# A change to a kernel

A Trainium2 kernel in raw Bass. Each change is traced through the code before it is run; then its result is given, and at the end why.

## The inputs

From the reference program:

~~~python
D_MODEL = 1024
BATCH = 1
SEQ = 256
DEPTH = 1
NORM_EPS = 1e-5
ATT_HEAD_DIM = 128
ATT_HEADS_PER_GROUP = 4
DILATED_GROUPS = ((128, 1), (512, 4), (2048, 16))
N_ATT_GROUPS = len(DILATED_GROUPS)
N_ATT_HEADS = N_ATT_GROUPS * ATT_HEADS_PER_GROUP
ATT_OUT_WIDTH = ATT_HEADS_PER_GROUP * ATT_HEAD_DIM
REL_BUCKETS = 32
REL_MAX_DIST = 2048
RET_HEADS = 4
RET_DK = 128
RET_DV = 256
RET_CHUNK = 128
ROPE_BASE = 10000.0
PROJ_SPLITS = (
    N_ATT_HEADS * ATT_HEAD_DIM, N_ATT_HEADS * ATT_HEAD_DIM, N_ATT_HEADS * ATT_HEAD_DIM,
    RET_HEADS * RET_DK, RET_HEADS * RET_DK,
    RET_HEADS * RET_DV, RET_HEADS * RET_DV,
    D_MODEL, D_MODEL,
)
PROJ_WIDTH = sum(PROJ_SPLITS)
PROJ_OFFSETS = tuple(int(v) for v in np.cumsum(PROJ_SPLITS)[:-1])
N_EXPERTS = 32
TOP_K = 4
D_EXPERT = 1024
SWIGLU_LIMIT = 7.0
SWIGLU_ALPHA = 1.702
MOE_BLOCK = 256
kernel_name = "hybrid_dilated_retention_moe_block"
_drawn_inputs = setup_inputs
def setup_inputs(seed: int = 0) -> dict:
    key = jax.random.key(seed)
    ks = jax.random.split(key, 16)
    D = D_MODEL
    nrm = jax.random.normal
    ret_w = RET_HEADS * RET_DV
    return {
        "x": nrm(ks[0], (BATCH, SEQ, D), jnp.float32),
        "norm_mix_g": 1.0 + 0.02 * nrm(ks[1], (DEPTH, D), jnp.float32),
        "w_in": nrm(ks[2], (DEPTH, D, PROJ_WIDTH), jnp.float32) * D ** -0.5,
        "rel_bias": 0.5 * nrm(ks[3], (REL_BUCKETS, N_ATT_HEADS), jnp.float32),
        "w_att_branch": nrm(ks[4], (DEPTH, ATT_OUT_WIDTH, D), jnp.float32) * ATT_OUT_WIDTH ** -0.5,
        "w_ret_branch": nrm(ks[5], (DEPTH, ret_w, D), jnp.float32) * ret_w ** -0.5,
        "w_out": nrm(ks[6], (DEPTH, D, D), jnp.float32) * D ** -0.5,
        "norm_ffn_g": 1.0 + 0.02 * nrm(ks[7], (DEPTH, D), jnp.float32),
        "w_router": nrm(ks[8], (DEPTH, D, N_EXPERTS), jnp.float32) * D ** -0.5,
        "b_router": 0.01 * nrm(ks[9], (DEPTH, N_EXPERTS), jnp.float32),
        "w1": nrm(ks[10], (DEPTH, N_EXPERTS, D, 2 * D_EXPERT), jnp.float32) * D ** -0.5,
        "b1": 0.01 * nrm(ks[11], (DEPTH, N_EXPERTS, 2 * D_EXPERT), jnp.float32),
        "w2": nrm(ks[12], (DEPTH, N_EXPERTS, D_EXPERT, D), jnp.float32) * D_EXPERT ** -0.5,
        "b2": 0.01 * nrm(ks[13], (DEPTH, N_EXPERTS, D), jnp.float32),
        "norm_final_g": 1.0 + 0.02 * nrm(ks[14], (D,), jnp.float32),
    }
def setup_inputs(seed=0):
    import zlib
    import numpy as np
    out = dict(_drawn_inputs(seed))
    spreads = {}
    factors = {'b1': 8.0, 'b2': 8.0, 'norm_final_g': 2.874}
    for name, (base, spread) in spreads.items():
        noise = np.random.default_rng([zlib.crc32(name.encode()), seed]).standard_normal(out[name].shape)
        drawn = base * np.exp(spread * noise) if base else spread * noise
        out[name] = jnp.asarray(drawn.astype(out[name].dtype))
    for name, factor in factors.items():
        out[name] = (out[name] * factor).astype(out[name].dtype)
    return out
~~~

## The kernel

This version passes the check below. Parts that the changes do not touch are left out, as marked.

~~~python
from contextlib import ExitStack
import numpy as np
import concourse.bass as bass
from concourse import mybir
ALU = mybir.AluOpType
ACT = mybir.ActivationFunctionType
AX = mybir.AxisListType
F32 = mybir.dt.float32
F32R = mybir.dt.float32r
BF16 = mybir.dt.bfloat16
I32 = mybir.dt.int32
U32 = mybir.dt.uint32
P = 128
D = 1024
T = 256
KC = D // P
TT = T // P
EPS = 1e-5
HALF = 512
SLOTS = 4
GROUPS = 3
N_ATT_HEADS = SLOTS * GROUPS
WINDOWS = ((128, 1), (512, 4), (2048, 16))
# ... lines 24 to 29 stand in the diff
TOP_K = 4
F = 1024
CAP = 64
# ... lines 33 to 40 left out
E_UNITS = W1_UNITS + W2_UNITS
# ... lines 42 to 45 left out
N_UNITS = N_EXP * E_UNITS
BIAS_ROWS = 3 * N_EXP
# ... lines 48 to 58 left out
def host_constants():
# ... lines 60 to 71 left out
    before = (p[:, None] < p[None, :]).astype(f)
# ... lines 73 to 76 left out
    lasting = np.concatenate([ident, before, ones, slot, own], axis=1)
    d = 255 - np.arange(384)
    exact = REL_BUCKETS // 2
    large = exact + (np.log(np.maximum(d, 1).astype(f) / f(exact)) / f(np.log(REL_MAX_DIST / exact))
                     * f(REL_BUCKETS - exact)).astype(np.int32)
    bucket = np.where(d < exact, np.maximum(d, 0), np.minimum(large, REL_BUCKETS - 1))
    onehot = (np.arange(REL_BUCKETS)[:, None] == bucket[None]).astype(f)
    mask = np.zeros((N_ATT_HEADS, 384), f)
    for g, (window, dilation) in enumerate(WINDOWS):
# ... lines 86 to 97 stand in the diff
        def sem(name):
            return ctx.enter_context(nc.semaphore(name))
        ps = ctx.enter_context(nc.psum_tensor("ps", [P, 8, HALF], F32))
        psf = ps[:, :, :].rearrange("p b n -> p (b n)")
        def bank(b, n=1):
            return psf[:, b * HALF:(b + n) * HALF]
# ... lines 104 to 111 left out
        A_W = sb("A_W", [P, 8192])
# ... lines 113 to 119 left out
        xb = sb("xb", [P, TT, D])
# ... lines 121 to 129 left out
        gain = sb("gain", [P, D])
        attT_lo = nc.alloc_sbuf_tensor_at("attT_lo", [P, SLOTS, T], F32R, offset=nc.sbuf_base - 4 * D)
        lasting = sb("lasting", [P, 5 * P])
        before_bf = sb("before_bf", [P, P], BF16)
        ones_bf = sb("ones_bf", [P, P], BF16)
# ... lines 135 to 141 stand in the diff
        bias_sb = sb("bias_sb", [P, 2 * F + D], BF16)
        ident = lasting[:, 0:P]
        slot_ids = lasting[:, 3 * P:4 * P]
        own = lasting[:, 4 * P:5 * P]
# ... lines 146 to 167 left out
        xT = [A_W[:, 5120 - 1024 * t:6144 - 1024 * t].rearrange("p (k q) -> p k q", k=KC) for t in range(TT)]
        junk = w2_flat[:, 0:D]
# ... lines 170 to 177 stand in the diff
        gates = route[:, 128:192].rearrange("p (t c) -> p t c", t=TT)
        s_one = route[:, 192:256].bitcast(BF16).rearrange("p (t s) -> p t s", t=TT)
        s_onef = route[:, 256:320]
        sel1 = route[:, 320:320 + CAP // 2].bitcast(BF16)
# ... lines 182 to 189 stand in the diff
        scale_rows = A_W[:, 4608:5120].rearrange("p (k s) -> p k s", k=KC)
        gl = A_W[:, 5120:5632]
        ul = A_W[:, 5632:6144]
        sg = A_W[:, 6144:6656]
# ... lines 194 to 201 left out
        last_y = A_W[:, 512:1024]
        last_sc = A_W[:, 1024:1024 + T]
        bias = bias_sb[0:BIAS_ROWS, :]
        bias_f = w2_flat[0:BIAS_ROWS, 4096:7168]
        mask_bf = sb("mask_bf", [P, TT, N_EXP], BF16)
# ... lines 207 to 216 left out
        ssum = small[:, 116:118]
        rs_rest = small[:, 118:120]
        rs_parts = small[:, 120:123].bitcast(BF16).rearrange("p (n t) -> p n t", n=3)
        warm = small[:, 140:141]
# ... lines 221 to 235 left out
        s_small = sem("router_loaded")
# ... lines 237 to 249 left out
        s_sq = sem("squares_summed")
        s_root = sem("roots_done")
# ... lines 252 to 288 left out
        s_wo = sem("w_out_done")
        s_x2 = sem("residual_ready")
        s_r2 = sem("residual_scales_ready")
# ... lines 292 to 295 left out
        s_lg = sem("logits_done")
        s_tk = sem("top_values_ready")
        s_tke = sem("gate_exps_done")
        s_mask = sem("routing_masks_ready")
# ... lines 300 to 303 left out
        s_rest_b = sem("bias_rests_ready")
        s_fin = sem("final_ready")
# ... lines 306 to 311 stand in the diff
        s_lo = sem("residual_low_parts")
        s_bf = sem("bf16_tables_ready")
        class Steps:
            def __init__(self, name):
# ... lines 316 to 329 left out
                self.ye = sem(f"{name}_y_stored")
# ... lines 331 to 333 left out
        main, extra = Steps("main"), Steps("extra")
        s_w2half = [sem(f"late_half_unit_loaded{n}") for n in range(6)]
        s_first = sem("first_tile_scattered")
        s_pair = [sem(f"ring_pair_loaded{j}") for j in range(RING // 2)]
        s_unit = [sem(f"w1_unit_of_first_or_last_or_extra_loaded{u}") for u in range(W1_UNITS)]
        s_used = sem("ring_units_used")
# ... lines 340 to 433 left out
        def x_part(part, t):
            return x_parts[:, (0, 1, 2, 4, 3, 5)[2 * part + t], :]
        HALVES = [(t, h, slice(h * HALF, (h + 1) * HALF)) for t in range(TT) for h in range(2)]
# ... lines 437 to 449 left out
        def _(sp):
# ... lines 451 to 536 left out
            for u in range(W1_UNITS):
                n = w1_number(N_EXP - 1, u)
                sp.wait_ge(s_used, freed_at(n))
                sp.dma_start(w1_tile(place(n)[0]), w1_source(N_EXP - 1, u)).then_inc(s_unit[u], 16)
            for n, (e, u) in enumerate(((N_EXP - 2, 0), (N_EXP - 2, 1), (N_EXP - 1, 0))):
                sp.wait_ge(s_used, freed_at(w2_number(e, u)))
# ... lines 543 to 546 left out
            sp.wait_ge(s_used, freed_at(N_UNITS - 1))
# ... lines 548 to 550 left out
            sp.wait_ge(s_lo, 2 * TT)
            sp.dma_start(gain[:, :], bass.AP(g_final.tensor, 0, [[0, P], [1, D]])).then_inc(s_gain, 16)
            sp.wait_ge(s_used, N_UNITS)
            sp.wait_ge(s_table, 1)
            n = sp.value_load(list_i[0:1, 0:1], min_val=0, max_val=MAX_EXTRA)
            with sp.If(n > 0):
                with sp.Fori(0, n) as i:
                    sp.wait_ge(s_scattered, i + N_EXP + 1)
                    e = sp.value_load(list_i[0:1, bass.ds(i + 32, 1)], min_val=0, max_val=N_EXP - 1)
                    for u in range(W1_UNITS):
                        sp.dma_start(w1_tile(w1_part(u)), w1_source(e, u)).then_inc(s_unit[u], 16)
# ... lines 562 to 568 stand in the diff
        def _(pool):
            pool.memset(ones_bf[:, :], 1.0).then_inc(s_const, 1)
            pool.memset(warm, 1.0).then_inc(s_const, 1)
            pool.memset(eps_col, EPS).then_inc(s_const, 1)
            pool.wait_ge(s_last, 16)
            pool.tensor_copy(before_bf[:, :], lasting[:, P:2 * P]).then_inc(s_bf, 1)
            pool.wait_ge(s_bload, 96)
            for c in range(3):
                cols = slice(c * D, (c + 1) * D)
                if c:
                    pool.wait_ge(s_bias, 4 * c)
                pool.tensor_copy(bias[:, cols], bias_f[:, cols]).then_inc(s_bias, 1)
                for part in (1, 2):
                    rows = slice(part * N_EXP, (part + 1) * N_EXP)
                    pool.wait_ge(s_bias, 4 * c + part)
                    pool.tensor_tensor(bias_f[rows, cols], bias_f[rows, cols], bias[rows, cols], ALU.subtract)\
                        .then_inc(s_rest_b, 1)
                    pool.wait_ge(s_rest_b, 3 * c + part)
                    pool.tensor_copy(bias[rows, cols], bias_f[rows, cols]).then_inc(s_bias, 1)
                rows = slice(2 * N_EXP, 3 * N_EXP)
                pool.wait_ge(s_bias, 4 * c + 3)
                pool.tensor_tensor(bias_f[rows, cols], bias_f[rows, cols], bias[rows, cols], ALU.subtract)\
                    .then_inc(s_rest_b, 1)
                pool.wait_ge(s_rest_b, 3 * c + 3)
                pool.tensor_copy(bias[rows, cols], bias_f[rows, cols]).then_inc(s_bias, 1)
# ... lines 594 to 600 stand in the diff
                pool.wait_ge(s_mid, m + 1)
                pool.tensor_tensor(x_part(2, t)[:, cols], rest[:, h], x_part(1, t)[:, cols], ALU.subtract)\
# ... lines 603 to 609 stand in the diff
            pool.tensor_tensor(rs_rest, rstd, rs_parts[:, 0, :], ALU.subtract).then_inc(s_rsp, 1)
            pool.wait_ge(s_rsp, 2)
# ... lines 612 to 617 stand in the diff
            rest_part(0)
            rest_part(1)
            low_part(2)
            low_part(3)
# ... lines 622 to 624 left out
            pool.memset(y_sb, 0.0).then_inc(main.ye, 1)
        @block.scalar
        def _(act):
            def store_projection(g):
                b = 2 * (g % 2)
                act.wait_ge(s_wu, UNITS * (g + 1))
                if g == 0:
                    act.activation(turned(A_QK[:, 0:1024]), rows_of(bank(b, 2)), ACT.Copy).then_inc(s_qk, 1)
                elif g < 8:
# ... lines 634 to 636 left out
                    act.activation(query_key_rows(g), low_sums, ACT.Copy).then_inc(s_qkl, 1)
                elif g < 11:
                    act.activation(vA[:, :, (g - 8) * HALF:(g - 7) * HALF], ps[:, b:b + 2, :], ACT.Copy).then_inc(s_proje, 1)
                elif g < 13:
                    act.activation(vR[:, :, (g - 11) * HALF:(g - 10) * HALF], ps[:, b:b + 2, :], ACT.Copy).then_inc(s_proje, 1)
                elif g < 15:
                    act.activation(gr[:, :, (g - 13) * HALF:(g - 12) * HALF], ps[:, b:b + 2, :], ACT.Silu).then_inc(s_proje, 1)
# ... lines 644 to 670 left out
            act.activation(rstd, ssq, ACT.Sqrt, bias=eps_col, scale=1.0 / D).then_inc(s_root, 1)
            def high_tokens(b):
                act.wait_ge(s_ht, b + 1)
                act.wait_ge(s_gcol, 1)
                for c in range(2 * b, 2 * b + 2):
                    last = act.activation(hT_hi[:, c, :], ps[:, 4 + b, (c % 2) * T:(c % 2 + 1) * T], ACT.Copy,
                                          scale=gmix_col[:, c:c + 1])
                last.then_inc(s_hte, 1)
            raw, hi, _ = unit_views(0)
            act.wait_ge(s_quarter[0], 16)
            act.activation(hi[:, 0, :], raw[:, 0, :], ACT.Copy).then_inc(s_w0, 1)
            act.wait_ge(s_ht, 1)
            act.wait_ge(s_gcol, 1)
            act.activation(hT_hi[:, 0, :], ps[:, 4, 0:T], ACT.Copy, scale=gmix_col[:, 0:1]).then_inc(s_w0, 1)
            act.activation(hi[:, 1, :], raw[:, 1, :], ACT.Copy).then_inc(s_wh, 1)
            act.activation(hT_hi[:, 1, :], ps[:, 4, T:2 * T], ACT.Copy, scale=gmix_col[:, 1:2]).then_inc(s_hte, 1)
            act.wait_ge(s_h, 1)
            act.activation(xn[:, 1, HALF:D], xb[:, 1, HALF:D], ACT.Copy, scale=rstd[:, 1:2]).then_inc(s_ha, 1)
# ... lines 689 to 695 left out
            act.dma_start(decay, c_decay.rearrange("p (h i) -> p h i", h=RH)).then_inc(s_decay, 16)
            act.dma_start(wr_sb[:, :, :].rearrange("p (u j) e -> p u j e", j=PAIR_ROWS),
# ... lines 698 to 704 stand in the diff
            store_and_split(1)
            act.wait_ge(s_tabd, 1)
# ... lines 707 to 709 left out
            act.dma_start(toep, bass.AP(scratch.tensor, 0, [[1, P], [384, N_ATT_HEADS], [1, T]])).then_inc(s_toep, 16)
            for g in range(3, 5):
                store_and_split(g)
            def exps(s):
                act.wait_ge(s_max, s + 1)
                act.activation(probs[:, s % 2, :, 0:P], probs[:, s % 2, :, 0:P], ACT.Exp,
                               bias=negmax[:, 2 * s:2 * s + 1], accum_out=denom[:, 2 * s:2 * s + 1]).then_inc(s_exp, 1)
                act.activation(probs[:, s % 2, :, P:384], probs[:, s % 2, :, P:384], ACT.Exp,
                               bias=negmax[:, 2 * s + 1:2 * s + 2],
                               accum_out=denom[:, 2 * s + 1:2 * s + 2]).then_inc(s_exp, 1)
            def store_pt(s):
                for g in range(GROUPS):
# ... lines 722 to 724 left out
                    act.activation(ptb[:, s % 2, g, :], ps[:, 4 + g, 0:384], ACT.Copy).then_inc(s_pte, 1)
# ... lines 726 to 746 left out
            def high_branch(r):
# ... lines 748 to 750 left out
                act.activation(hi, raw, ACT.Copy).then_inc(s_wh, 1)
            def high_out(k):
# ... lines 753 to 755 left out
                act.activation(hi, raw, ACT.Copy).then_inc(s_wh, 1)
# ... lines 757 to 775 left out
            def high_part(n):
                t, h, cols = HALVES[n]
                act.wait_ge(s_x2, n + 1)
                act.activation(x_part(0, t)[:, cols], x2[:, t, cols], ACT.Copy).then_inc(s_hi, 1)
            def root_mean_square(t):
                act.activation(bank(4, 2), x2[:, t, :], ACT.Square, accum_out=ssq2[:, t:t + 1]).then_inc(s_sq, 1)
                act.wait_ge(s_sq, TT + t + 1)
                act.activation(rstd[:, t:t + 1], ssq2[:, t:t + 1], ACT.Sqrt, bias=eps_col, scale=1.0 / D)\
                    .then_inc(s_root, 1)
            def middle_part(n):
                t, h, cols = HALVES[n]
                act.wait_ge(s_rest, (n + 2) % 4 + 1)
                act.activation(x_part(1, t)[:, cols], rest[:, h], ACT.Copy).then_inc(s_mid, 1)
            act.activation(warm, warm, ACT.Sqrt)
            high_part(0)
            high_part(1)
            for h in range(2):
                act.wait_ge(s_xt, h + 1)
                act.activation(xT[0][:, 4 * h:4 * h + 4, :].rearrange("p k q -> p (k q)"), bank(h), ACT.Copy)\
# ... lines 795 to 810 stand in the diff
                                   ACT.Copy).then_inc(s_res, 1)
            store_residual(0)
            def sigmoid(s, i):
                act.wait_ge(s.g, i + 1)
                act.activation(sg, gl, ACT.Sigmoid, scale=ALPHA).then_inc(s.sig, 1)
            def store_act(s, i):
                act.wait_ge(s.at, i + 1)
                act.activation(actT, bank(2), ACT.Copy).then_inc(s.ate, 1)
# ... lines 819 to 829 left out
            act.activation(warm, warm, ACT.Sigmoid)
            sigmoid(main, N_EXP - 1)
            act.wait_ge(main.at, N_EXP)
# ... lines 833 to 851 stand in the diff
                for c in range(KC):
                    for t in range(TT):
# ... lines 854 to 856 left out
                        mm.then_inc(done, 1)
            def keep_busy(count, n=P):
# ... lines 859 to 865 stand in the diff
            keep_busy(49, 72)
            def transpose_tokens(b):
# ... lines 868 to 876 left out
            def tokens_both(k):
                row = hT_both[:, k * T:(k + 1) * T]
                return bass.AP(row.tensor, row.offset, [row.ap[0], [hT_apart, 2], [1, T]])
            def project(g, behind_first_row=None):
# ... lines 881 to 887 left out
                for u in range(UNITS):
                    pe.wait_ge(s_wl, UNITS * g + u + 1)
                    for kk in range(2):
                        k = 2 * u + kk
                        first, last = k == 0, k == KC - 1
# ... lines 893 to 1047 left out
            def add_out(k, t, half):
                mh, ml = mergedT_hi[:, k, t * P:(t + 1) * P], mergedT_lo[:, k, t * P:(t + 1) * P]
                _, wh, wl = wout_views(k)
                cols = slice(half * HALF, (half + 1) * HALF)
# ... lines 1052 to 1062 left out
            def logits(t, ks):
                for k in ks:
                    rows = wr_sb[:, k, :].rearrange("p (a e) -> p a e", a=1).broadcast_to([P, 4, N_EXP])
                    mm = pe.matmul(ps[:, t, 0:P].rearrange("p (a e) -> p a e", a=4), xT[t][:, k, :], rows,
                                   start=(k == 0), stop=(k == KC - 1))
                return mm
            def fill(b, count):
                for _ in range(count):
                    pe.matmul(ps[:, b, P:2 * P], ones_bf[:, :], ones_bf[:, :], start=True, stop=True)
# ... lines 1072 to 1093 left out
            for t, stored in enumerate((s_xte, s_xte1)):
                pe.wait_ge(stored, 1)
                logits(t, range(4))
# ... lines 1097 to 1107 stand in the diff
            def gather_residual(ks):
# ... lines 1109 to 1121 stand in the diff
                        mm = pe.matmul(ps[:, 3, 0:CAP], rs_parts[:, part, t:t + 1].broadcast_to([P, P]), s_one[:, t, :],
                                       start=(part == 0 and t == 0), stop=(part == 2 and t == 1))
                return mm
            def gather(s, i, scaled=False):
# ... lines 1126 to 1128 left out
                for k in range(KC):
                    for part in range(3):
                        for t in range(TT):
                            mm = pe.matmul(ps[:, 2, k * CAP:(k + 1) * CAP], row_columns(x_part(part, t), k),
                                           s_one[:, t, :], start=(part == 0 and t == 0), stop=(part == 2 and t == 1))
# ... lines 1134 to 1140 stand in the diff
                                       s_one[:, 1, :], start=False, stop=(part == 2), skip_group_check=True)
                    if part == 0:
                        pe.wait_ge(s_rsp, 4)
                        for n in range(3):
                            scales = pe.matmul(ps[:, 3, 0:CAP], rs_parts[:, n, 1:2].broadcast_to([P, P]), s_one[:, 1, :],
# ... lines 1146 to 1176 left out
            def hidden(i, first, rounds, behind_first_unit):
                pe.wait_ge(main.x, i + 1)
                for u in range(W1_UNITS):
                    flat, landed, count = place(first + u)
# ... lines 1181 to 1219 left out
            def project_down(i, first, rounds=0):
                down_bias(main, i)
                for u in range(W2_UNITS):
                    flat, landed, count = place(first + u)
# ... lines 1224 to 1257 left out
            def down_last():
# ... lines 1259 to 1279 left out
                mm.then_inc(s_used, 1)
# ... lines 1281 to 1293 left out
            def scatter(s, i):
                pe.wait_ge(s.ye, i + 1)
                pe.wait_ge(s.swe, i + 1)
                for t in range(TT):
                    mm = scatter_tile(t, sc_w, y_sb)
# ... lines 1299 to 1312 stand in the diff
            hidden_first()
            def expert(i, k, rounds):
# ... lines 1315 to 1319 left out
                pe.wait_ge(main.ye, i + 1)
# ... lines 1321 to 1342 left out
        def _(dve):
            chain = [0]
            def link(ins):
                chain[0] += 1
                ins.then_inc(s_dve, 1)
                dve.wait_ge(s_dve, chain[0])
            def root_mean_square():
                dve.wait_ge(s_root, 1)
                link(dve.reciprocal(rstd, rstd))
# ... lines 1352 to 1358 left out
            def low_tokens(b):
                dve.wait_ge(s_hte, b + 1)
                for c in range(2 * b, 2 * b + 2):
                    last = dve.scalar_tensor_tensor(hT_lo[:, c, :], ps[:, 4 + b, (c % 2) * T:(c % 2 + 1) * T],
# ... lines 1363 to 1365 left out
            for b in range(2):
                for t in range(TT):
                    last = scale_tokens(t, slice(2 * b * P, 2 * (b + 1) * P))
# ... lines 1369 to 1459 left out
            for t in range(TT):
                dve.wait_ge(s_ro, t + 1)
                for h in range(RH):
                    last = dve.bn_stats(bns[:, 4 * t + h, :], ret_head(t, h))
            link(last)
            for n in range(8):
                last = dve.bn_aggr(mv[:, n, :], bns[:, n, :])
            link(last)
            dve.tensor_scalar(rrstd, mv[:, :, 1], EPS, None, ALU.add).then_inc(s_rv, 1)
# ... lines 1469 to 1473 left out
            for t in range(TT):
                for h in range(RH):
                    n = 4 * t + h
                    last = dve.tensor_scalar(gr[:, t, h * DV:(h + 1) * DV], gr[:, t, h * DV:(h + 1) * DV],
                                             rrstd[:, n:n + 1], None, ALU.mult)
                link(last)
                for h in range(RH):
                    n = 4 * t + h
                    last = dve.scalar_tensor_tensor(gr[:, t, h * DV:(h + 1) * DV], ret_head(t, h), mv[:, n, 0:1],
                                                    gr[:, t, h * DV:(h + 1) * DV], ALU.subtract, ALU.mult)
                last.then_inc(s_rg, 1)
                for u in range(2):
# ... lines 1486 to 1492 stand in the diff
                raw, hi, lo = branch_views(r)
                dve.wait_ge(s_wh, LAST_UNIT + r + 1)
# ... lines 1495 to 1499 left out
            def gate_att(h, b):
                cols = slice(h * HALF, (h + 1) * HALF)
                dve.wait_ge(s_proje, 9)
                dve.wait_ge(s_wu, BRANCH_DONE[2 * h])
                dve.tensor_tensor(gateA[:, :, cols], gateA[:, :, cols], ps[:, b:b + TT, :], ALU.mult).then_inc(s_atg, 1)
            def merge(h, b):
                cols = slice(h * HALF, (h + 1) * HALF)
# ... lines 1507 to 1510 left out
                dve.tensor_tensor(merged[:, h], gateA[:, :, cols], gateR[:, :, cols], ALU.add).then_inc(s_mg, 1)
# ... lines 1512 to 1543 left out
            def residual(t):
                dve.wait_ge(s_x[t], 32)
                for h in range(2):
                    dve.wait_ge(s_wo, t * (h + 1) + 1)
                    cols = slice(h * HALF, (h + 1) * HALF)
                    dve.tensor_tensor(in_row_pairs(x2[:, t, cols])[:, 0], by_row_pair(xb[:, t, cols])[:, 0],
                                      by_row_pair(bank(4 + 2 * t + h))[:, 0], ALU.add).then_inc(s_x2, 1)
            def residual_scale(t):
                dve.wait_ge(s_root, t + 2)
                dve.reciprocal(rstd[:, t:t + 1], rstd[:, t:t + 1]).then_inc(s_r2, 1)
                dve.wait_ge(s_r2, t + 1)
            residual(0)
            residual(1)
# ... lines 1557 to 1573 stand in the diff
                link(dve.scalar_tensor_tensor(posm[:, t, 0:N_EXP], ps[:, t, 256:288], 1.0, mask_bf[:, t, :],
                                              ALU.add, ALU.mult))
# ... lines 1576 to 1579 left out
            dve.tensor_scalar(s_onef, slot_ids[:, 0:CAP], posm[:, 0, 0:1], None, ALU.is_equal).then_inc(s_slots0, 1)
# ... lines 1581 to 1585 left out
            def slots(s, i, col):
                for t in range(TT):
                    last = dve.tensor_scalar(s_one[:, t, :], slot_ids[:, 0:CAP], posm[:, t, bass.ds(col, 1)], None,
                                             ALU.is_equal)
                last.then_inc(s.slots, 1)
            def choose_bias(tile, done, col):
                dve.tensor_scalar(tile[0:BIAS_ROWS, :], lasting[0:BIAS_ROWS, 2 * P:2 * P + CAP],
                                  own[0:BIAS_ROWS, bass.ds(col, 1)], None, ALU.mult).then_inc(done, 1)
            gain_of_row = g_col[:, :].rearrange("p (k a) -> p k a", a=1).broadcast_to([P, KC, CAP])
            def store_scales(s, i, scale):
                dve.wait_ge(s.gathered, i * 2 + 1)
                rows = ps[:, 3, 0:CAP].rearrange("p (a s) -> p a s", a=1).broadcast_to([P, KC, CAP])
                dve.tensor_tensor(scale, rows, gain_of_row, ALU.mult).then_inc(s.scales, 1)
            def store_x(s, i, scale):
                dve.wait_ge(s.scales, i + 1)
                dve.wait_ge(s.gathered, i * 2 + 2)
                dve.tensor_tensor(XT, bank(2).rearrange("p (k s) -> p k s", k=KC), scale, ALU.mult).then_inc(s.x, 1)
# ... lines 1603 to 1605 left out
            for n, rows in enumerate((slice(0, W1_ROWS), slice(W1_ROWS, KC))):
                count = rows.stop - rows.start
# ... lines 1608 to 1615 left out
                dve.tensor_tensor(XT_first[:, rows, :], bank(2).rearrange("p (k s) -> p k s", k=KC)[:, rows, :],
                                  scale_rows[:, rows, :], ALU.mult).then_inc(main.x if n else s_xfirst, 1)
            choose_bias(sel1, main.sel1, 0)
            choose_bias(sel2, main.sel2, 0)
            for b in range(1, 4):
                last = dve.tensor_scalar(posm[:, :, b * N_EXP:(b + 1) * N_EXP], posm[:, :, 0:N_EXP], -1.0 * b * CAP,
                                         None, ALU.add)
            link(last)
# ... lines 1624 to 1636 stand in the diff
            link(last)
            link(dve.tensor_reduce(lists[0:1, 64:65], keys, AX.X, ALU.add))
            link(dve.tensor_copy(list_i[0:1, 0:1], lists[0:1, 64:65]))
            link(dve.tensor_tensor(keys, keys, item_sb[:, :], ALU.mult))
            link(dve.max(lists[0:1, 64:72], keys))
# ... lines 1642 to 1646 left out
            for b in range(1, 4):
                last = dve.tensor_scalar(lists[0:1, 80:96] if b == 1 else lists[0:1, 96 + 16 * (b - 2):112 + 16 * (b - 2)],
# ... lines 1649 to 1654 left out
            def gated_slots(s, i, col, e):
                for t in range(TT):
                    last = dve.tensor_scalar(s_w[:, t, :], slot_ids, posm[:, t, bass.ds(col, 1)],
                                             gates[:, t, bass.ds(e, 1)], ALU.is_equal, ALU.mult)
                last.then_inc(s.wslots, 1)
            def hidden_done(i):
                dve.wait_ge(s_used, i * E_UNITS + 2 * W1_UNITS - E_UNITS)
# ... lines 1662 to 1687 left out
            dve.wait_ge(s_used, W1_UNITS - 1)
            choose_bias(sel1, main.sel1, 1)
            slots(main, 2, 2)
            dve.wait_ge(s_used, W1_UNITS)
# ... lines 1692 to 1709 left out
            down_done(N_EXP - 2)
            store_y(main, N_EXP - 2)
# ... lines 1712 to 1718 stand in the diff
                dve.wait_ge(main.sel1, N_EXP)
                dve.wait_ge(main.sel2, N_EXP)
                with dve.Fori(0, n) as i:
                    item = dve.value_load(list_i[0:1, bass.ds(i + 16, 1)], min_val=0, max_val=P - 1)
# ... lines 1723 to 1731 left out
                    dve.wait_ge(extra.w2_used, i * W2_UNITS + W2_UNITS)
                    store_y(extra, i)
# ... lines 1734 to 1745 stand in the diff
    import numpy as _np
    import concourse.bacc as _bacc
# ... lines 1748 to 1753 left out
        args.append(nc.dram_tensor(name, a.shape, _mybir.dt.from_np(a.dtype), kind="ExternalInput").ap())
# ... lines 1755 to 1765 left out
~~~

## The check

Each version is built for the chip and then run in the instruction-level simulator with its race detector on. The run must end, and the outputs must be finite and agree with the reference within bounds. A version can fail by a data race, a semaphore race, a deadlock, NaN or inf, wrong values, a read of memory that it has not written, or a refusal by the build. The simulator fills memory that was never written with NaN and refuses most reads of bytes that still belong to an earlier tile.

## Change 1, to the kernel above

~~~diff
--- before.py
+++ after.py
@@ -24,6 +24,7 @@
 ATT_SCALE = 128.0 ** -0.5
 REL_BUCKETS, REL_MAX_DIST = 32, 2048
 MASKED = -1.0e30
+NO_LOGIT = 3.0e38
 RH = 4
 DV = 256
 N_EXP = 32
@@ -86,12 +87,11 @@
         seen = (d >= 0) & (d % dilation == 0) & (d <= window)
         mask[g * SLOTS:(g + 1) * SLOTS] = np.where(seen, 0.0, MASKED)
     item = np.tile((P - np.arange(P, dtype=f)), (1, 1))
-    e_of = np.tile(np.arange(N_EXP, dtype=f), (P, 1))
     return {"c_early": early, "c_lasting": lasting, "c_decay": decay, "c_onehot": onehot,
-            "c_mask": mask, "c_item": item, "c_expert": e_of}
+            "c_mask": mask, "c_item": item}
 def hybrid_block_kernel(nc, x_in, g_mix, w_in, rel_bias, w_att, w_ret, w_out, g_ffn, w_router, b_router,
                         w1, b1, w2, b2, g_final, c_early, c_lasting, c_decay, c_onehot, c_mask, c_item,
-                        c_expert, out):
+                        out):
     with ExitStack() as ctx:
         def sb(name, shape, dt=F32):
             return ctx.enter_context(nc.sbuf_tensor(name, shape, dt))
@@ -135,7 +135,6 @@
         wr_sb = sb("wr_sb", [P, KC, N_EXP])
         br_sb = sb("br_sb", [P, N_EXP])
         item_sb = sb("item_sb", [1, P])
-        expert_sb = sb("expert_sb", [P, N_EXP])
         g_col = sb("g_col", [P, KC])
         g_rows = sb("g_rows", [KC, P])
         small = sb("small", [P, 192])
@@ -170,8 +169,8 @@
         rest = gain[:, :].rearrange("p (h d) -> p h d", h=2)
         x2 = A_W[:, 6144:8192].rearrange("p (t d) -> p t d", t=TT)
         route = sb("route", [P, 384])
-        chosen = lasting[:, P:2 * P].bitcast(BF16).rearrange("p (t j e) -> p t j e", t=TT, j=TOP_K)
-        weighed = A_W[:, 5632:5888].rearrange("p (t j e) -> p t j e", t=TT, j=TOP_K)
+        powers = A_W[:, 5632:5696].rearrange("p (t e) -> p t e", t=TT)
+        emptied = A_W[:, 5696:5760].rearrange("p (t e) -> p t e", t=TT)
         keys = A_W[0:1, 5888:6016]
         posm = A_PT[:, 0:256].rearrange("p (t c) -> p t c", t=TT)
         top = route[:, 0:128]
@@ -182,8 +181,6 @@
         sel2 = route[:, 320 + CAP // 2:320 + CAP].bitcast(BF16)
         lists = wr_sb[0:1, 0:4, :].rearrange("p k e -> p (k e)")
         list_i = lists.bitcast(I32)
-        ids = top[:, 16:32].rearrange("p (t j) -> p t j", t=TT)
-        gexp = top[:, 96:104].rearrange("p (t j) -> p t j", t=TT)
         gden = top[:, 104:106]
         lowest = top[:, 106:108].rearrange("p (t j) -> p t j", t=TT)
         XT = A_W[:, 4096:4608].rearrange("p (k s) -> p k s", k=KC)
@@ -306,6 +303,7 @@
         s_scattered = sem("scattered")
         s_wr = sem("router_scaled")
         s_hi = sem("residual_high_parts")
+        s_hi_last = sem("last_residual_high_part")
         s_rest = sem("residual_rests_ready")
         s_mid = sem("residual_middle_parts")
         s_xte1 = sem("second_tile_x_transposed_stored")
@@ -562,7 +560,7 @@
                     for u in range(W2_UNITS):
                         sp.dma_start(w2_tile(w2_part(u)), w2_source(e, u)).then_inc(s_extra2[u], 16)
             for n, (t, h, cols) in enumerate(HALVES):
-                sp.wait_ge(s_fin, n + 1)
+                sp.wait_ge(*((s_sq, 3 * TT + 1) if n == 3 else (s_fin, n + 1)))
                 sp.dma_start(out[t * P:(t + 1) * P, cols], xb[:, t, cols]).then_inc(s_out, 16)
             sp.wait_ge(s_out, 16 * 2 * TT)
         @block.gpsimd
@@ -594,7 +592,7 @@
             pool.wait_ge(s_bias, 12)
             def rest_part(n):
                 t, h, cols = HALVES[n]
-                pool.wait_ge(s_hi, n + 1)
+                pool.wait_ge(*((s_hi_last, 1) if n == 3 else (s_hi, n + 1)))
                 pool.tensor_tensor(rest[:, h], x2[:, t, cols], x_part(0, t)[:, cols], ALU.subtract).then_inc(s_rest, 1)
             def low_part(m):
                 t, h, cols = HALVES[(2, 3, 0, 1)[m]]
@@ -603,7 +601,6 @@
                     .then_inc(s_lo, 1)
             rest_part(2)
             rest_part(3)
-            low_part(0)
             pool.wait_ge(s_r2, TT)
             pool.tensor_copy(rs_parts[:, 0, :], rstd).then_inc(s_rsp, 1)
             pool.wait_ge(s_rsp, 1)
@@ -612,6 +609,7 @@
             pool.tensor_copy(rs_parts[:, 1, :], rs_rest).then_inc(s_rsp, 1)
             pool.wait_ge(s_rsp, 3)
             pool.tensor_tensor(rs_parts[:, 2, :], rs_rest, rs_parts[:, 1, :], ALU.subtract).then_inc(s_rsp, 1)
+            low_part(0)
             low_part(1)
             pool.wait_ge(main.x, 1)
             pool.wait_ge(s_lo, TT)
@@ -698,7 +696,6 @@
                           w_router.rearrange("(u p j) e -> p u j e", p=P, j=PAIR_ROWS)).then_inc(s_small, 16)
             act.dma_start(br_sb[:, :], bass.AP(b_router.tensor, 0, [[0, P], [1, N_EXP]])).then_inc(s_small, 16)
             act.dma_start(item_sb[:, :], c_item).then_inc(s_small, 16)
-            act.dma_start(expert_sb[:, :], c_expert).then_inc(s_small, 16)
             with nc.allow_non_contiguous_dma(reason="1024 words, off the critical path"):
                 act.dma_start(g_col[:, :].rearrange("p (u j) -> p u j", j=PAIR_ROWS),
                               g_ffn.rearrange("(u p j) -> p u j", p=P, j=PAIR_ROWS)).then_inc(s_small, 16)
@@ -795,16 +792,15 @@
                     .then_inc(s_xte, 1)
             high_part(2)
             root_mean_square(0)
-            high_part(3)
+            root_mean_square(1)
             middle_part(2)
-            root_mean_square(1)
             middle_part(3)
             middle_part(0)
             middle_part(1)
             act.wait_ge(s_tk, 1)
             for t in range(TT):
-                act.activation(gexp[:, t, :], top[:, 8 * t:8 * t + 4], ACT.Exp, bias=lowest[:, t, :],
-                               accum_out=gden[:, t:t + 1]).then_inc(s_tke, 1)
+                act.activation(powers[:, t, :], top[:, 32 + t * 32:64 + t * 32], ACT.Exp, bias=lowest[:, t, :])\
+                    .then_inc(s_tke, 1)
             def store_residual(t):
                 for h in range(2):
                     act.activation(by_row_pair(bank(4 + 2 * t + h))[:, 0], in_row_pairs(x2[:, t, h * HALF:(h + 1) * HALF])[:, 0],
@@ -833,19 +829,24 @@
             act.activation(last_actT, bank(0), ACT.Copy).then_inc(main.ate, 1)
             act.wait_ge(s_table, 1)
             n = act.value_load(list_i[0:1, 0:1], min_val=0, max_val=MAX_EXTRA)
+            act.activation(warm, warm, ACT.Sqrt)
+            act.wait_ge(s_used, N_UNITS)
+            act.activation(last_y[:, D // 4:HALF], ps[:, 1, D // 4:HALF], ACT.Copy).then_inc(main.ye, 1)
             with act.If(n > 0):
                 with act.Fori(0, n) as i:
                     sigmoid(extra, i)
                     store_act(extra, i)
                 act.wait_ge(s_scattered, n + N_EXP + 1)
                 act.activation(unused, eps_col, ACT.Copy)
-            act.activation(warm, warm, ACT.Sqrt)
+                act.activation(warm, warm, ACT.Sqrt)
             for t in range(TT):
                 act.wait_ge(*((s_scattered, N_EXP + 1) if t else (s_first, 1)))
                 act.activation(junk, bank(4 + 2 * t, 2), ACT.Square, accum_out=ssum[:, t:t + 1]).then_inc(s_sq, 1)
                 act.wait_ge(s_sq, 2 * TT + t + 1)
                 act.activation(ssum[:, t:t + 1], ssum[:, t:t + 1], ACT.Sqrt, bias=eps_col, scale=1.0 / D)\
                     .then_inc(s_root, 1)
+            act.wait_ge(s_r2, TT + 1)
+            act.activation(xb[:, 1, HALF:D], xb[:, 1, HALF:D], ACT.Copy, scale=ssum[:, 1:2]).then_inc(s_sq, 1)
         @block.tensor
         def _(pe):
             def transposes(src, first_bank, done):
@@ -859,7 +860,7 @@
                 for _ in range(count):
                     pe.matmul(ps[:, 1, 0:n], ones_bf[:, :], ones_bf[:, 0:n], start=True, stop=True)
             pe.wait_ge(s_const, 1)
-            keep_busy(81, 72)
+            keep_busy(91, 64)
             pe.wait_ge(s_ident, 16)
             pe.wait_ge(s_grows, 16)
             pe.transpose(ps[:, 3, 0:KC], g_rows[:, :], ident[0:KC, 0:KC]).then_inc(s_gt, 1)
@@ -1097,11 +1098,10 @@
                 pe.wait_ge(stored, 2)
                 if t == 0:
                     logits(0, range(4, KC)).then_inc(s_lg, 1)
-            logits(1, range(4, 7))
+            logits(1, range(4, 5))
             pe.wait_ge(s_mask, 1)
             pe.matmul(ps[:, 0, 256:288], before_bf[:, :], mask_bf[:, 0, :], start=True, stop=True).then_inc(s_pos, 1)
-            logits(1, range(7, KC)).then_inc(s_lg, 1)
-            fill(2, 6)
+            logits(1, range(5, KC)).then_inc(s_lg, 1)
             pe.wait_ge(s_slots0, 1)
             pe.matmul(ps[:, 3, 0:CAP], rstd[:, 0:1].broadcast_to([P, P]), s_onef, start=True, stop=False,
                       skip_group_check=True)
@@ -1109,13 +1109,13 @@
                 for k in ks:
                     pe.matmul(ps[:, 2, k * CAP:(k + 1) * CAP], row_columns(x2[:, 0, :], k), s_onef, start=(k == 0),
                               stop=False, skip_group_check=True)
-            gather_residual(range(6))
+            gather_residual(range(4))
             pe.wait_ge(s_mask, TT)
             pe.matmul(ps[:, 1, 256:288], before_bf[:, :], mask_bf[:, 1, :], start=True, stop=False)
             pe.matmul(ps[:, 1, 256:288], ones_bf[:, :], mask_bf[:, 0, :], start=False, stop=True)
             pe.matmul(ps[:, 1, 288:320], ones_bf[:, :], mask_bf[:, 0, :], start=True, stop=False)
             pe.matmul(ps[:, 1, 288:320], ones_bf[:, :], mask_bf[:, 1, :], start=False, stop=True).then_inc(s_pos, 1)
-            gather_residual(range(6, KC))
+            gather_residual(range(4, KC))
             def gather_scales():
                 for part in range(3):
                     for t in range(TT):
@@ -1134,7 +1134,8 @@
                 mm.then_inc(s.gathered, 1)
             def gather_first():
                 pe.wait_ge(main.slots, 1)
-                for part, (ready, count) in enumerate(((s_hi, 2 * TT), (s_mid, 2), (s_lo, 2))):
+                pe.wait_ge(s_hi_last, 1)
+                for part, (ready, count) in enumerate(((s_hi, 2 * TT - 1), (s_mid, 2), (s_lo, 2))):
                     pe.wait_ge(ready, count)
                     for k in range(KC):
                         mm = pe.matmul(ps[:, 2, k * CAP:(k + 1) * CAP], row_columns(x_part(part, 1), k),
@@ -1299,14 +1300,14 @@
                 mm.then_inc(s_scattered, 1)
             def scatter_last():
                 scatter_tile(0, sc_w, y_sb)
-                pe.wait_ge(main.ye, N_EXP + 1)
+                pe.wait_ge(main.ye, N_EXP + 2)
                 pe.wait_ge(main.swe, N_EXP + 1)
                 scatter_tile(0, last_sc, last_y).then_inc(s_first, 1)
                 scatter_tile(1, last_sc, last_y).then_inc(s_scattered, 1)
             def second_scales():
                 pe.wait_ge(main.slots, 2)
                 gather_scales().then_inc(main.gathered, 1)
-            fill(0, 6)
+            fill(0, 2)
             gather_first()
             fill(0, 6)
             pe.wait_ge(s_bias, 12)
@@ -1486,7 +1487,8 @@
                     low(16 * UNITS + 2 + 2 * t + u)
             for u in range(17 * UNITS + 2, LAST_UNIT):
                 low(u)
-            dve.wait_ge(s_small, 80)
+            link(dve.memset(top[:, 108:120], NO_LOGIT))
+            dve.wait_ge(s_small, 64)
             for k in range(KC):
                 dve.tensor_scalar(wr_sb[:, k, :], wr_sb[:, k, :], g_col[:, k:k + 1], None, ALU.mult).then_inc(s_wr, 1)
             def low_branch(r):
@@ -1557,17 +1559,18 @@
             for h in range(2):
                 dve.wait_ge(s_xt, h + 3)
                 dve.tensor_copy(xT[1][:, 4 * h:4 * h + 4, :].rearrange("p k q -> p (k q)"), bank(2 + h)).then_inc(s_xte1, 1)
+            dve.wait_ge(s_x2, 2 * TT)
+            dve.tensor_copy(x_part(0, 1)[:, HALF:D], x2[:, 1, HALF:D]).then_inc(s_hi_last, 1)
             lg = [top[:, 32 + t * 32:64 + t * 32] for t in range(TT)]
             best = top[:, 0:16].rearrange("p (t j) -> p t j", t=TT)
             def choose_experts(t):
                 dve.wait_ge(s_lg, t + 1)
                 link(dve.scalar_tensor_tensor(lg[t], ps[:, t, 0:N_EXP], rstd[:, t:t + 1], br_sb[:, :], ALU.mult, ALU.add))
                 link(dve.max(best[:, t, :], lg[t]))
-                link(dve.max_index(ids[:, t, :].bitcast(U32), best[:, t, :], lg[t]))
-                experts = expert_sb[:, :].rearrange("p (a e) -> p a e", a=1).broadcast_to([P, TOP_K, N_EXP])
-                owners = ids[:, t, 0:TOP_K].bitcast(U32).rearrange("p (j a) -> p j a", a=1).broadcast_to([P, TOP_K, N_EXP])
-                link(dve.tensor_tensor(chosen[:, t], experts, owners, ALU.is_equal))
-                dve.tensor_reduce(mask_bf[:, t, :], chosen[:, t].rearrange("p j e -> p e j"), AX.X, ALU.max).then_inc(s_mask, 1)
+                row = top[:, 8 * t:8 * t + TOP_K]
+                wanted = bass.AP(row.tensor, row.offset, [row.ap[0], [108, 2], [1, TOP_K]])
+                link(dve.match_replace(emptied[:, t, :], wanted, lg[t], -NO_LOGIT))
+                dve.tensor_tensor(mask_bf[:, t, :], emptied[:, t, :], lg[t], ALU.not_equal).then_inc(s_mask, 1)
             def positions(t):
                 dve.wait_ge(s_mask, t + 1)
                 dve.wait_ge(s_pos, t + 1)
@@ -1624,13 +1627,12 @@
             slots(main, 1, 1)
             dve.tensor_scalar(lowest, best[:, :, 0:1], -1.0, None, ALU.mult).then_inc(s_tk, 1)
             dve.wait_ge(s_tke, TT)
+            link(dve.tensor_tensor(powers, powers, mask_bf[:, :, :], ALU.mult))
+            link(dve.tensor_reduce(gden, powers, AX.X, ALU.add))
             link(dve.reciprocal(gden, gden))
             for t in range(TT):
-                last = dve.tensor_scalar(gexp[:, t, :], gexp[:, t, :], gden[:, t:t + 1], None, ALU.mult)
+                last = dve.tensor_scalar(gates[:, t, :], powers[:, t, :], gden[:, t:t + 1], None, ALU.mult)
             link(last)
-            shares = gexp.rearrange("p t (j a) -> p t j a", a=1).broadcast_to([P, TT, TOP_K, N_EXP])
-            link(dve.tensor_tensor(weighed, chosen, shares, ALU.mult))
-            link(dve.tensor_reduce(gates, weighed.rearrange("p t j e -> p t e j"), AX.X, ALU.add))
             for b in range(4):
                 last = dve.tensor_scalar(keys[:, b * N_EXP:(b + 1) * N_EXP], lists[0:1, 96:128],
                                          float(b * CAP) if b else 1.0e9, None, ALU.is_gt)
@@ -1712,7 +1714,7 @@
             dve.wait_ge(main.sw, N_EXP)
             dve.tensor_copy(last_sc, ps[:, 2, 0:T]).then_inc(main.swe, 1)
             dve.wait_ge(s_used, N_UNITS)
-            dve.tensor_copy(last_y, bank(1)).then_inc(main.ye, 1)
+            dve.tensor_copy(last_y[:, 0:D // 4], ps[:, 1, 0:D // 4]).then_inc(main.ye, 1)
             n = dve.value_load(list_i[0:1, 0:1], min_val=0, max_val=MAX_EXTRA)
             with dve.If(n > 0):
                 dve.wait_ge(s_scattered, N_EXP + 1)
@@ -1734,12 +1736,15 @@
                 dve.wait_ge(s_scattered, n + N_EXP + 1)
                 dve.memset(lists[0:1, 64:65], 0.0)
             dve.wait_ge(s_gain, 16)
-            for n, (t, h, cols) in enumerate(HALVES):
+            for t, h, cols in HALVES:
                 if h == 0:
-                    dve.wait_ge(s_root, TT + t + 2)
-                    link(dve.reciprocal(ssum[:, t:t + 1], ssum[:, t:t + 1]))
-                dve.scalar_tensor_tensor(xb[:, t, cols], bank(4 + 2 * t + h), ssum[:, t:t + 1], gain[:, cols],
-                                         ALU.mult, ALU.mult).then_inc(s_fin, 1)
+                    dve.wait_ge(*((s_scattered, N_EXP + 1) if t else (s_first, 1)))
+                link(dve.tensor_tensor(xb[:, t, cols], bank(4 + 2 * t + h), gain[:, cols], ALU.mult))
+            dve.wait_ge(s_root, TT + 3)
+            dve.reciprocal(ssum, ssum).then_inc(s_r2, 1)
+            dve.wait_ge(s_r2, TT + 1)
+            for t, h, cols in HALVES[0:3]:
+                dve.tensor_scalar(xb[:, t, cols], xb[:, t, cols], ssum[:, t:t + 1], None, ALU.mult).then_inc(s_fin, 1)
 _INS = ["x", "norm_mix_g", "w_in", "rel_bias", "w_att_branch", "w_ret_branch", "w_out", "norm_ffn_g",
         "w_router", "b_router", "w1", "b1", "w2", "b2", "norm_final_g"]
 def kernel(**inputs):
~~~

### Trace

1. The hunks in order:
- Constants: `NO_LOGIT` is added; `c_expert`, its argument and `expert_sb` go.
- Views: `chosen`, `weighed`, `ids` and `gexp` go; `powers` (A_W 5632:5696) and `emptied` (A_W 5696:5760) come.
- New semaphore `s_hi_last`.
- SP: the fourth output store waits on `s_sq` 7 instead of `s_fin` 4.
- Pool: `rest_part(3)` waits on `s_hi_last`; `low_part(0)` moves behind the scale parts.
- ACT loads: the `expert_sb` load goes.
- ACT residual: `high_part(3)` goes; `root_mean_square(1)` now directly follows `root_mean_square(0)`; Exp covers 32 logits into `powers`.
- ACT tail: Sqrt warm-up earlier, a copy of bank 1 columns 256:512 into `last_y`, and a final scaling of `xb[:, 1, HALF:D]`.
- PE: filler counts, the logits and gather splits, the `s_hi` count 3, and `main.ye` at `N_EXP + 2`.
- DVE: memset of `top[:, 108:120]`, `s_small` 64, the copy for `x_part(0, 1)`, `match_replace`, new gates, `last_y` columns 0:256, and a final stage reading banks 4 to 7 earlier.

2. Constants and loads. `args` and `c_item` still agree with the printed signature. Five printed or counted loads gave 80; removing one gives 64, which the DVE wait names. This closes.

3. Counts of `s_hi`. ACT now runs `high_part` 0, 1, 2, giving 3. `rest_part(2)` waits for 3, and `gather_first` waits for `2 * TT - 1` = 3 plus `s_hi_last` 1. `rest_part(3)` waits for `s_hi_last` 1, set by the DVE copy after `dve.wait_ge(s_x2, 2 * TT)`. Pool cannot read `x_part(0, 1)` second half before it is written.

4. What did `high_part(3)` also supply? Its body holds `act.wait_ge(s_x2, n + 1)`, which for n = 3 is `s_x2 >= 4`. In the old order it stood before `root_mean_square(1)`. The new ACT order is `high_part(0)` (wait 1), `high_part(1)` (wait 2), two `s_xt` waits (1 and 2), `high_part(2)` (wait 3), `root_mean_square(0)`, `root_mean_square(1)`.

The last one runs `act.activation(bank(4, 2), x2[:, t, :], ACT.Square, ...)` with t = 1 and so reads all of `x2[:, 1, 0:1024]`. Columns 512:1024 are written by DVE `residual(1)` at h = 1, whose increment is the fourth of `s_x2`. `root_mean_square` itself waits only on `s_sq`, which ACT sets.

5. Could another wait supply that order? `s_sq >= 3` in `root_mean_square(0)` is ACT's own increment. `s_xt >= 2` comes from the PE transposes of tile 0, whose data need only the first two `s_x2` increments. Whether PE waited for `s_x2` 4 before them is in left-out lines. DVE's write at h = 1 waits for `s_wo` 3, which orders PE before DVE and not DVE before ACT. On the printed lines nothing orders ACT's read of `x2[:, 1, 512:1024]` after that write. It is a probable race, resting on the left-out PE lines not closing it.

6. Banks in the same place: `root_mean_square(1)` writes banks 4 and 5, while DVE `residual(1)` reads 6 and 7. There is no bank conflict there.

7. Routing. For t = 0 `wanted` names columns 0 to 3 and 108 to 111; for t = 1, 8 to 11 and 116 to 119. All lie inside the memset 108:120 or in `best`, and the memset is linked. `lowest` at 106:108 is clear of it. The value 3.0e38 matches no logit, so exactly four logits become -3.0e38 and `not_equal` gives the mask.

`emptied` overlays xT[0] (A_W 5120:6144). `choose_experts(0)` waits for `s_lg` 1, placed on the last matmul of `logits(0)`, and matmuls complete in order. The overlay closes.

8. Gates. ACT's Exp waits for `s_tk`, issued after both `lg` rows were linked. DVE waits for `s_tke` 2, multiplies by `mask_bf`, reduces to `gden` [P, 2], takes the reciprocal and writes `gates`, each linked. The quotient equals a softmax over the four selected experts. Values hold.

9. PE order. `logits(1)` is split at 5, with the position matmul in bank 0 between; bank 1's open group is untouched. `s_lg` 2 is still set before the wait for `s_slots0`. The bank 2 gather starts at k = 0 with its own `start`. No cycle appears: `s_mask` 2 needs `s_lg` 2, ACT's two roots and DVE work. Pool's `low_part(0)` moved behind `s_r2` 2, which needs ACT's two roots, DVE and PE's `s_lg` 1 and `s_pos` 1.

10. The `last_y` copy. ACT waits `s_used` at `N_UNITS` and copies `ps[:, 1, D // 4:HALF]`; DVE waits for the same value and copies `ps[:, 1, 0:D // 4]`. Both read bank 1 over all partitions, and neither waits on the other. The Trainium skill's PSUM page says any two different engines on one bank and quadrant collide, reads against reads and disjoint columns included. This is an unordered bank conflict.

The count: memset 1, stores 0 to 30 give 31, the two halves give 2, so 34 = `N_EXP + 2`. That wait needs both halves. An earlier `main.ye` wait that ACT's increment might meet lies partly in left-out lines.

11. Final stage. DVE used to wait for `s_root`, hence after the Square. It now waits for `(s_first, 1)` for t = 0 and reads banks 4 and 5 with `dve.tensor_tensor(xb[:, t, cols], bank(4 + 2 * t + h), ...)`. ACT waits for the same `(s_first, 1)` and reads `bank(4 + 2 * t, 2)`. With t = 1, both wait for `s_scattered` 33 and read banks 6 and 7. Nothing orders ACT against DVE, so the same conflict occurs there.

12. Tail counts. `s_root` goes 1, 3, then 5 = `TT + 3`. `s_sq` goes 2, 4, 6, then 7 = `3 * TT + 1`. `s_r2` goes 2, then 3. ACT's scaling of `xb` follows `s_r2` 3, after the linked DVE writes. SP's stores 0 to 2 use `s_fin` 1 to 3. No hang or early store.

13. Ranking. The missing `s_x2` 4 before `root_mean_square(1)` comes first in the program, subject to the left-out PE waits. The conflicts on bank 1 and banks 4 to 7 between ACT and DVE follow, shown wholly by printed lines. Arithmetic, counts and overlays otherwise hold. All faults are of one kind: unordered accesses. The forecast is a data race, most likely on the second half of `x2[:, 1]`; doubt remains over the left-out PE waits and over how the simulator treats two reads of a bank.

Verdict before the run: it fails with a data race (chance of passing: 22 in 100).

### Result

The version failed with a data race.

~~~text
RaceCondition: Single-core race (core 0)
READ(A_W) without proper synchronization with prior op WRITE(A_W) which is DVE instruction #234, but this READ is only synchronized with DVE instructions through #233.
Prior Instruction I-5200 : DVE TensorTensor wait:S[w_out_done]>=3 out=[dt.float32@A_W_set+7680:[[8192, 128], [1, 512]]] in=[dt.float32@xb_set+1536:[[2048, 128], [2, 2], [4, 128], [1, 2]], dt.float32@ps_set+3584:[[4096, 128], [2, 2], [4, 128], [1, 2]]] op=AluOpType.add  update:S[residual_ready]++1
Current Instruction I-982 : ACT Activation out=[dt.float32@ps_set+2048:[[4096, 128], [1, 1024]], dt.float32@small_set+113:[[192, 128], [1, 1]]] in=[dt.float32@A_W_set+7168:[[8192, 128], [1, 1024]], 0, 1, 0] func=ActivationFunctionType.Square  update:S[squares_summed]++1
~~~

## Trying a fix

Step 4 found this. I-982 is ACT's Square for t = 1, and I-5200 is the DVE add of `residual(1)`, h = 1, at A_W 7680, whose increment is the fourth of `residual_ready`. ACT needs `s_x2` at `2 * TT` before that Square, where `high_part(3)` supplied it.

~~~diff
--- before.py
+++ after.py
@@ -793,4 +793,5 @@
             high_part(2)
             root_mean_square(0)
+            act.wait_ge(s_x2, 2 * TT)
             root_mean_square(1)
             middle_part(2)
~~~

The wait counts all four `s_x2` increments, so the Square and the later ACT reads of `x2[:, 1]` follow both writes. It stands where `high_part(3)` waited for the same count, so no new cycle is expected. A second fault may have been hidden: the ACT and DVE reads of bank 1 and banks 4 to 7 remain unordered, if the check counts reads against reads, and earlier `main.ye` waits lie partly in left-out lines. Chance of passing: 80 in 100.

The patched version failed with a data race.

~~~text
PsumBankConflict: PSUM bank conflict (core 0): Activation READ(ps) and the earlier DVE READ(ps) both use PSUM bank 1, partitions 0-31, and nothing orders them: the earlier instruction is DVE instruction #731 and engine Activation is only synchronized with DVE instructions through #729. Two engines may not access one 2048-byte PSUM bank within the same 32-partition quadrant at the same time, reads included and whether or not their bytes overlap (here partitions 0-127 on DVE and 0-127 on Activation): the bank is one single-ported RAM per partition and the hardware does not arbitrate. On trn2 the NEFF runs to completion and NRT reports TRAINIUM_NC_ERROR_TYPE_PSUM_COLLISION (NRT_EXEC_COMPLETED_WITH_ERR, code 1004), a colliding read can return corrupted data and a colliding Activation or DVE write is mostly dropped; measured for every pairing of a PE write, an Activation read or write and a DVE read or write in one block, clean across quadrants and across banks. Order the two with a semaphore wait, or put them on different banks. (neuron-cc's scheduler fences such pairs, in a pass concour
~~~

### A second try, on top of the first

The first fault is gone; this conflict, which it hid, is the one step 10 named. The earlier access is DVE #731, a read of bank 1; the current one is Activation's, ordered only through DVE #729. The message is cut at its end. They are likely the two halves of the `last_y` copy: both wait only for `s_used` at `N_UNITS`, and the change added the ACT half. DVE's half raises `main.ye` to 1 + 31 + 1 = `N_EXP + 1`, so ACT must wait for that count. Step 11's slip is the same: DVE's gain products share the waits of ACT's Squares, on banks 4 to 7. `s_sq` stands at `2 * TT` before the Squares, so DVE has to wait for `2 * TT + t + 1`. This keeps both divided stages, and the gain product still needs no root.

~~~diff
--- before.py
+++ after.py
@@ -833,4 +833,5 @@
             act.activation(warm, warm, ACT.Sqrt)
             act.wait_ge(s_used, N_UNITS)
+            act.wait_ge(main.ye, N_EXP + 1)
             act.activation(last_y[:, D // 4:HALF], ps[:, 1, D // 4:HALF], ACT.Copy).then_inc(main.ye, 1)
             with act.If(n > 0):
@@ -1740,5 +1741,5 @@
             for t, h, cols in HALVES:
                 if h == 0:
-                    dve.wait_ge(*((s_scattered, N_EXP + 1) if t else (s_first, 1)))
+                    dve.wait_ge(s_sq, 2 * TT + t + 1)
                 link(dve.tensor_tensor(xb[:, t, cols], bank(4 + 2 * t + h), gain[:, cols], ALU.mult))
             dve.wait_ge(s_root, TT + 3)
~~~

ACT's half now follows DVE's, and its increment comes after the first 33, so earlier `main.ye` waits cannot count it. DVE reads banks 4 and 5 after the first Square and 6 and 7 after the second; PE's writes are ordered through ACT. ACT's seventh `s_sq` increment follows `s_r2` 3, so no cycle appears. What remains is an unseen conflict in left-out lines or a value error at the end. Chance of passing: 88 in 100.

The patched version passed the check.

The pass confirms the three waits together; the patched version was not run on a chip. They cure the faults: each orders accesses that nothing ordered. The waits of the second try give up the overlap of the two `last_y` copies and of each gain product with its tile's Square. No message named banks 4 to 7, and no run tested that wait alone. The `main.ye` wait is the only added wait that bears on bank 1, so the pass bears out the pair that the second try called likely. "ACT must wait" is too strong: the bank conflict would also go if DVE's half waited for ACT's. Whether an earlier `main.ye` wait could then count ACT's increment rests on left-out lines. The 31 stores are partly in left-out lines, and so are the first two increments of `s_sq`.

## Why change 1 failed

Engines run in parallel and are ordered only through semaphores, as the Trainium skill's overview page says. Before the change, the `act.wait_ge(s_x2, n + 1)` inside `high_part(3)` protected the second tile's Square. On a chip ACT could square stale columns, and `rstd` for that tile would be wrong (not run).

The second fault has its own rule, from the Trainium skill's PSUM page: two engines may not use one bank and quadrant at the same time, even when both read. Before the change DVE alone copied `last_y`, and `s_root` held its final reads of banks 4 to 7 behind ACT's Squares.

The trace in hindsight. The forecast was right; step 4 decided the first failure. Step 5 left open whether the omitted PE waits close it; the result shows they do not.

Step 10 decided the second failure, and the doubt in step 13 over how the simulator treats two reads of a bank is settled: it refuses them when they are by two engines, unordered and in one quadrant. Step 11 applies the same rule to banks 4 to 7, which no message named; the patched version orders both places. Step 5 and step 10's count leaned on left-out lines.

To carry over. When a helper call is moved to another engine, list the semaphore waits inside it and check which later instructions on the old engine relied on them, as the Square relied on `s_x2` 4 in `high_part(3)`. When work on one PSUM bank is split between two engines whose accesses share a 32-partition quadrant, order them even where both only read.
